# A change to a kernel

A Trainium2 kernel in raw Bass. Each change is traced through the code before it is run; then its result is given, and at the end why.

## The inputs

From the reference program:

~~~python
D_MODEL = 1024
BATCH = 1
SEQ = 2048
DEPTH = 1
MEM_LEN = 256
N_MIXERS = 2
CHUNK = 64
NORM_EPS = 1e-6
GLA_HEADS = 4
GLA_DK = (D_MODEL // 2) // GLA_HEADS
GLA_DV = D_MODEL // GLA_HEADS
GLA_GATE_RANK = 16
GLA_TAU = 16.0
HGRN_EXPAND = 128
HGRN_HEADS = D_MODEL // HGRN_EXPAND
HGRN_DF = HGRN_EXPAND
HGRN_FDIM = HGRN_HEADS * HGRN_DF
HGRN_DI = D_MODEL // HGRN_HEADS
XA_HEADS = 4
XA_DH = 128
XA_DIM = XA_HEADS * XA_DH
MLP_HIDDEN = 4 * D_MODEL
MIX_OUT_DIM = D_MODEL + XA_DIM
GLA_SPLITS = (GLA_HEADS * GLA_DK, GLA_HEADS * GLA_DK, GLA_HEADS * GLA_DV, GLA_GATE_RANK, D_MODEL, XA_DIM)
HGRN_SPLITS = (HGRN_FDIM, HGRN_FDIM, D_MODEL, D_MODEL, XA_DIM)
GLA_IN_DIM = sum(GLA_SPLITS)
HGRN_IN_DIM = sum(HGRN_SPLITS)
kernel_name = "hybrid_gla_hgrn2_memxattn_sqrelu"
_drawn_inputs = setup_inputs
def setup_inputs(seed: int = 0) -> dict:
    key = jax.random.key(seed)
    ks = jax.random.split(key, 20)
    n_gla = len(range(0, DEPTH, N_MIXERS))
    n_hgrn = len(range(1, DEPTH, N_MIXERS))
    f32 = jnp.float32
    def w(k, shape, fan_in):
        return jax.random.normal(k, shape, f32) * (fan_in ** -0.5)
    def gain(k, shape):
        return 1.0 + 0.02 * jax.random.normal(k, shape, f32)
    return {
        "x": jax.random.normal(ks[0], (BATCH, SEQ, D_MODEL), f32),
        "mem": jax.random.normal(ks[1], (BATCH, MEM_LEN, D_MODEL), f32),
        "norm_mix": gain(ks[2], (DEPTH, D_MODEL)),
        "norm_mem": gain(ks[3], (DEPTH, D_MODEL)),
        "w_kv": w(ks[4], (DEPTH, D_MODEL, 2 * XA_DIM), D_MODEL),
        "w_out": w(ks[5], (DEPTH, MIX_OUT_DIM, D_MODEL), MIX_OUT_DIM),
        "norm_mlp": gain(ks[6], (DEPTH, D_MODEL)),
        "w_up": w(ks[7], (DEPTH, D_MODEL, MLP_HIDDEN), D_MODEL),
        "w_down": w(ks[8], (DEPTH, MLP_HIDDEN, D_MODEL), MLP_HIDDEN),
        "gla_w_in": w(ks[9], (n_gla, D_MODEL, GLA_IN_DIM), D_MODEL),
        "gla_w_gate2": w(ks[10], (n_gla, GLA_GATE_RANK, GLA_HEADS * GLA_DK), GLA_GATE_RANK),
        "gla_b_gate": 0.1 * jax.random.normal(ks[11], (n_gla, GLA_HEADS * GLA_DK), f32),
        "gla_out_gain": gain(ks[12], (n_gla, GLA_DV)),
        "hgrn_w_in": w(ks[13], (n_hgrn, D_MODEL, HGRN_IN_DIM), D_MODEL),
        "hgrn_lower_bounds": 0.1 * jax.random.normal(ks[14], (DEPTH, HGRN_FDIM), f32),
        "hgrn_out_gain": gain(ks[15], (n_hgrn, HGRN_DI)),
        "final_norm": gain(ks[16], (D_MODEL,)),
    }
def setup_inputs(seed=0):
    import zlib
    import numpy as np
    out = dict(_drawn_inputs(seed))
    spreads = {}
    factors = {'norm_mix': 2.81,
     'norm_mem': 8.0,
     'norm_mlp': 9.997,
     'gla_out_gain': 18.874,
     'final_norm': 8.103}
    for name, (base, spread) in spreads.items():
        noise = np.random.default_rng([zlib.crc32(name.encode()), seed]).standard_normal(out[name].shape)
        drawn = base * np.exp(spread * noise) if base else spread * noise
        out[name] = __import__('jax').numpy.asarray(drawn.astype(out[name].dtype))
    for name, factor in factors.items():
        out[name] = (out[name] * factor).astype(out[name].dtype)
    return out
~~~

## The kernel

This version passes the check below. Parts that the changes do not touch are left out, as marked.

~~~python
from contextlib import ExitStack
import numpy as np
import concourse.bass as bass
from concourse import mybir
F32 = mybir.dt.float32
F32R = mybir.dt.float32r
BF16 = mybir.dt.bfloat16
U8 = mybir.dt.uint8
ALU = mybir.AluOpType
ACT = mybir.ActivationFunctionType
AX_X = mybir.AxisListType.X
P = 128
# ... lines 13 to 48 left out
CHUNK = 2048
FCOLS = CHUNK // KD
KG = 4
# ... lines 52 to 55 left out
UPS = HIDDEN // FCOLS
GROUPS = 4
DEPTH = UPS // GROUPS
NEXT_X = 15
RING = DEPTH + 1
# ... lines 61 to 77 left out
MLP = []
for _g in range(GROUPS):
    _first = 0 if _g == 0 else DEPTH * _g + 1
    MLP += [("up", c) for c in range(_first, min(DEPTH * (_g + 1) + 1, UPS))]
    MLP += [("down", _g, j) for j in range(len(PRODUCTS))]
LAST_UP = MLP.index(("up", UPS - 1))
PLAIN_UPS = 4
LATE_UPS = UPS - PLAIN_UPS
LATE_RING = DEPTH
LATE_UP_A = (("M1", A11, 0), ("M2", A12, 1), ("M6", S2, 2), ("M5", S1, 3))
LATE_UP_B = (("M7", S3, 1), ("M3", S4, 0), ("M4", A22, 2))
LATE_MLP = []
for _g in range(GROUPS):
    for _c in range(DEPTH * _g, DEPTH * (_g + 1)):
        LATE_MLP += [("up", _c)] if _c < PLAIN_UPS else [("up a", _c), ("up b", _c)]
    LATE_MLP += [("down", _g, j) for j in range(len(PRODUCTS))]
LATE_LAST_UP = LATE_MLP.index(("up b", UPS - 1))
X_SQUARES = {("down", 1, 1): 0, ("down", 1, 5): 1, ("down", 2, 1): 2, ("down", 2, 5): 3}
X_LOADS = {("down", 1, 0): 0, ("down", 1, 4): 1, ("down", 2, 0): 2, ("down", 2, 4): 3}
def late_bank(c, name):
    return {"M2": 6, "M5": 1, "M3": 1}.get(name, 7 if c % 2 else 0)
# ... lines 99 to 104 stand in the diff
class Signal:
    def __init__(self, sem, before, per_block, step=1, first=None, second=None):
        self.sem, self.before, self.per_block, self.step = sem, before, per_block, step
        self.first = per_block if first is None else first
        self.second = per_block if second is None else second
    def at(self, n, k):
        ahead = sum((self.first, self.second, self.per_block)[min(m, 2)] for m in range(n))
        return self.sem, (ahead + self.before + k + 1) * self.step
    def early(self, k):
        return self.sem, (k + 1) * self.step
def is_mixed(parts):
    return len(parts) == 2 and parts[0][:2] != parts[1][:2]
class UseOrder:
    def __init__(self, uses):
        self.count = [0] * 8
        self.place = {}
        for bank, name in uses:
# ... lines 122 to 133 left out
def block_uses(plain):
# ... lines 135 to 174 left out
    for what in MLP if plain else LATE_MLP:
# ... lines 176 to 239 left out
class Layout:
    def __init__(self, out_chunks, plain):
        self.mlp = C_OUT + out_chunks
        self.steps = MLP if plain else LATE_MLP
# ... lines 244 to 248 left out
def build(nc, x, mem, norm_mix, norm_mem, w_kv, w_out, norm_mlp, w_up, w_down, w_in, w_gate2, b_gate,
          out_gain, final_norm, rung_masks, identity, scan_mask, x_columns, mem_columns, w_mix, w_out_mix, w_up_mix, out):
    with ExitStack() as ctx:
        def sb(name, shape, dt=F32):
            return ctx.enter_context(nc.sbuf_tensor(name, shape, dt))
        def sem(name):
            return ctx.enter_context(nc.semaphore(name))
# ... lines 256 to 312 left out
        with ExitStack() as mlp:
# ... lines 314 to 318 left out
            u_parts = mlp.enter_context(nc.sbuf_tensor("u_parts", [P, 8, HALF], F32))
# ... lines 320 to 345 left out
        with ExitStack() as mix:
            mix.enter_context(nc.sbuf_tensor("before_y_rows", [P, 47 * 256], F32))
            over_y_and_state = mix.enter_context(nc.sbuf_tensor("over_y_and_state", [P, 4, 512], F32))
# ... lines 349 to 369 left out
        mix_slots = [over_y_and_state[:], sr[:, 4:8, :], u_parts[:].rearrange("p (b x) t -> p b (x t)", b=4)]
        mix_slots += [xin[:, 2 * s:2 * s + 2, :].rearrange("p t (b c) -> p (t b) c", b=2) for s in range(2)]
        mix_slots += [late_rows[:]]
# ... lines 373 to 456 left out
        part_loaded = [Signal(sem(f"part_loaded{s}"), 0, sum(is_mixed(parts) for parts in OUT_PIECES[s::2]), 16, 0)
                       for s in range(2)]
        y_hi_ready = Signal(sem("y_hi_ready"), 0, len(Y_LOWS), 1, 2 * TILES)
        mix_ready = Signal(sem("mix_ready"), 0, len(Y_LOWS), 1, 2 * TILES)
        y_sum_ready = Signal(sem("y_sum_ready"), 0, 4, 1, 0)
        y_sum_hi_ready = Signal(sem("y_sum_hi_ready"), 0, 4, 1, 0)
        y_sum_lo_ready = Signal(sem("y_sum_lo_ready"), 0, 4, 1, 0)
        mem_sum_step = Signal(sem("mem_sum_step"), 0, 4, 1, 0)
        mem_sum_hi_ready = Signal(sem("mem_sum_hi_ready"), 0, 4, 1, 0)
        mem_sum_lo_ready = Signal(sem("mem_sum_lo_ready"), 0, 4, 1, 0)
        square_ready = Signal(sem("square_ready"), 0, 2 * PLAIN_UPS, 1, 2 * UPS)
        relu_ready = Signal(sem("relu_ready"), 0, LATE_UPS, 1, 0)
        body_ready = Signal(sem("body_ready"), 0, LATE_UPS, 1, 0)
        corner_ready = Signal(sem("corner_ready"), 0, LATE_UPS, 1, 0)
        s12_sum_ready = Signal(sem("s12_sum_ready"), 0, 2, 1, 0)
        s34_sum_ready = Signal(sem("s34_sum_ready"), 0, 2, 1, 0)
        s_hi_ready = Signal(sem("s_hi_ready"), 0, 4, 1, 0)
# ... lines 474 to 479 stand in the diff
        u_hi_ready = Signal(sem("u_hi_ready"), 0, 2 * UPS)
        u_ready = Signal(sem("u_ready"), 2, 2 * UPS)
        sums_order = (S1, S2, S4, S3)
        mix_loaded = [sem(f"mix_loaded{s}") for s in range(6)]
        mix_made = sem("mix_made")
        mix_stored = [sem(f"mix_stored{s}") for s in range(6)]
        out_ready = Signal(sem("out_ready"), 0, TILES)
        dve_step = sem("dve_step")
        def bank_count(n, name, more):
            uses = layout(n).uses
            bank, index = uses.place[name]
            ahead = FIRST.uses.count[bank] + (n - 1) * OTHERS.uses.count[bank] if n else 0
            return bank, EARLY.count[bank] + ahead + index + more
        def full(n, name):
            bank, count = bank_count(n, name, 1)
            return bank_full[bank], count
        def empty(n, name):
# ... lines 497 to 536 left out
        win, wout, wup, wdown, wkv = rows(w_in), rows(w_out), rows(w_up), rows(w_down), rows(w_kv)
# ... lines 538 to 561 left out
        def mix_slot(j):
            if j >= MIX_STEPS:
                return (4, 4, 4, 0, 5, 1)[j - MIX_STEPS]
            return j % 3 if j < MIX_EARLY else 3 + j % 2
        def mix_uses(j):
            return sum(mix_slot(before) == mix_slot(j) for before in range(j))
        def slot_uses(slot, n):
            return sum(mix_slot(j) == slot for j in range(MIX_STEPS + (OUT_MIX if n else 0)))
        def mlp_source(s):
            if MLP[s][0] == "up":
                return wup[:, :, FCOLS * MLP[s][1]:FCOLS * (MLP[s][1] + 1)], KD
            g, operand = MLP[s][1], PRODUCTS[MLP[s][2]][2]
            if operand >= T1:
                return w_mix[:, g, operand - T1, :, :], DEPTH
            row, col = {B11: (0, 0), B21: (1, 0), B22: (1, 1)}[operand]
            return wdown[:, 2 * DEPTH * g + row:2 * DEPTH * (g + 1):2, 512 * col:512 * (col + 1)], DEPTH
        def late_weights(s):
            what = LATE_MLP[s]
            if what[0] == "up":
                return wup[:, :, FCOLS * what[1]:FCOLS * (what[1] + 1)], KD
            g, operand = what[1], PRODUCTS[what[2]][2]
            if operand >= T1:
                return w_mix[:, g, operand - T1, :, :], DEPTH
            row, col = {B11: (0, 0), B21: (1, 0), B22: (1, 1)}[operand]
            return wdown[:, 2 * DEPTH * g + row:2 * DEPTH * (g + 1):2, 512 * col:512 * (col + 1)], DEPTH
# ... lines 587 to 594 left out
        def chunk_source(i):
            if i >= C_OUT:
                d, kg = (i - C_OUT) // 3, OUT_ORDER[(i - C_OUT) % 3]
                return wout[:, KG * kg:KG * (kg + 1), 512 * d:512 * (d + 1)]
            if C_V <= i < C_R:
                d, kg = divmod(i - C_V, 2)
                return win[:, KG * kg:KG * (kg + 1), COL_V + 512 * d:COL_V + 512 * (d + 1)]
            start = max(s for s in first_cols if s <= i)
            col = first_cols[start] + FCOLS * (i - start)
            return win[:, :, col:col + FCOLS]
        def as_kblocks(tensor, slot, kblocks):
            return tensor[:, slot, :].rearrange("p (k c) -> p k c", k=kblocks)
        block = ctx.enter_context(nc.Block())
        @block.sync
        def _(sp):
            def load(n, i, source, kblocks):
                sp.wait_ge(*hi_split.at(n, last_piece(i - 2)))
# ... lines 612 to 619 stand in the diff
                    load(n, i, *late_weights(s))
                    return
                c, first = what[1], what[0] == "up a"
                sp.wait_ge(*hi_split.at(n, last_piece(i - 2)))
                sp.wait_ge(*lo_split.at(n, last_piece(i - 2)))
                cols, to = wup[:, :, FCOLS * c:FCOLS * (c + 1)], raw[:, i % 2, :]
                if first:
                    sp.dma_start(to[:, 0:1024].rearrange("p (k c) -> p k c", k=KD), cols[:, :, 0:P])\
                        .then_inc(up_part_loaded[i % 2].sem, 16)
                    sp.dma_start(to[:, 1024:2048].rearrange("p (e x) -> p e x", e=2), w_up_mix[:, c - PLAIN_UPS, 0:2, :])\
                        .then_inc(raw_loaded[i % 2].sem, 16)
                else:
                    sp.dma_start(to[:, 0:512].rearrange("p (k c) -> p k c", k=KG), cols[:, KG:KD, P:2 * P])\
                        .then_inc(up_part_loaded[i % 2].sem, 16)
                    sp.dma_start(to[:, 512:1536].rearrange("p (e x) -> p e x", e=2), w_up_mix[:, c - PLAIN_UPS, 2:4, :])\
                        .then_inc(raw_loaded[i % 2].sem, 16)
            def load_x_row(n, t, x_next):
                if t == 0:
                    sp.wait_ge(*s_lo_ready.at(n, 3))
                else:
                    sp.wait_ge(*ssq_ready.at(n, TILES + t - 1))
                sp.dma_start(tail[:], x_tiles[:, x_next + t, :]).then_inc(x_row_loaded.sem, 16)
            def load_next_columns(n, x_col):
                for p in range(KD // 2):
                    sp.dma_start(next_x[:, 2 * p:2 * p + 2, :], x_cols[:, 2 * p:2 * p + 2, x_col:x_col + BLOCK])                        .then_inc(columns_loaded[p].sem, 16)
            def mix_load(j):
                slot = mix_slot(j)
                if mix_uses(j):
                    sp.wait_ge(mix_stored[slot], 16 * mix_uses(j))
                to = mix_slots[slot].rearrange("p (k d) c -> p k (d c)", k=2)
                if j < MIX_STEPS:
                    source = wdown[:, 2 * j:2 * j + 2, :]
                else:
                    k = j - MIX_STEPS
                    first, step = (k, KG) if k < KG else (KD + k - KG, 2)
                    source = wout[:, first:first + step + 1:step, :]
                sp.dma_start(to, source).then_inc(mix_loaded[slot], 16)
            def mix_store(j):
                slot = mix_slot(j)
                sp.wait_ge(mix_made, j + 1)
                to = w_mix[:, j // DEPTH, :, j % DEPTH, :] if j < MIX_STEPS else w_out_mix[:, :, j - MIX_STEPS, :]
                sp.dma_start(to, mix_slots[slot]).then_inc(mix_stored[slot], 16)
            mix_work = {1: [(mix_load, 2)], 3: [(mix_store, 0), (mix_load, 3)], 4: [(mix_store, 1), (mix_load, 4)],
                        5: [(mix_store, 2), (mix_load, 5)], 6: [(mix_store, 3)], 7: [(mix_store, 4)],
                        8: [(mix_store, 5)], C_OUT + 3: [(mix_load, 6), (mix_load, 7)],
                        C_OUT + 5: [(mix_store, 6), (mix_load, 8)], FIRST.mlp: [(mix_store, 7), (mix_load, 9)],
                        FIRST.mlp + 2: [(mix_store, 8), (mix_load, 10)], FIRST.mlp + 3: [(mix_store, 9), (mix_load, 11)],
# ... lines 667 to 691 left out
            def load_block(n, x_row, x_next, x_col, out_row, first):
                c_mlp, chunks = enter_block(n)
                for i in range(1, c_mlp):
                    if i == C_OUT and not first:
                        for slot in (4, 0, 5, 1):
                            sp.wait_ge(mix_stored[slot], 16 * slot_uses(slot, n))
# ... lines 698 to 701 left out
                    if i == 2 and not first:
                        for t in range(TILES):
                            store_out(n, out_row, t)
                    if n == 1 and i == 2:
                        sp.wait_ge(*weights_used.at(n, -1))
                    if n == 1 and i == 3:
                        sp.wait_ge(*out_stored.at(n, -1))
                    if n == 1:
                        for work, j in out_mix_work.get(i, ()):
                            work(j)
                    if i == C_OUT + (3 if first else 5):
                        sp.wait_ge(*read(n, ("oT", TILES - 1, 1)))
                        sp.dma_start(xres[:, :, :], x_tiles[:, x_row:x_row + TILES, :])\
                            .then_inc(xres_loaded.sem, 16)
                    if first:
                        for work, j in mix_work.get(i, ()):
                            work(j)
# ... lines 719 to 725 stand in the diff
                        if s == LATE_LAST_UP + 3 and n < BLOCKS - 1:
                            sp.wait_ge(*weights_used.at(n, last_piece(c_mlp + LATE_LAST_UP)))
                            load_next_columns(n, x_col)
                for s in range(len(MLP)) if first else ():
                    if s == NEXT_X:
                        sp.wait_ge(*weights_used.at(n, last_piece(c_mlp - 1)))
                        for slot in range(3, 5):
                            sp.wait_ge(mix_stored[slot], 16 * slot_uses(slot, n))
                        sp.dma_start(xin[:, :, :], x_tiles[:, x_next:x_next + TILES, :])\
                            .then_inc(xin_loaded.sem, 16)
                    if MLP[s] == ("down", 0, 0):
                        for slot in range(3):
                            sp.wait_ge(mix_stored[slot], 16 * slot_uses(slot, n))
                    if s and MLP[s][0] == "down" and MLP[s - 1][0] == "up" and MLP[s][1] < GROUPS - 1:
                        for slot in range(3, 5):
                            made = sum(mix_slot(j) == slot for j in range(DEPTH * (MLP[s][1] + 1)))
# ... lines 742 to 760 stand in the diff
                    load(n, chunks, chunk_source(0), KD)
            def load_kv(i):
                if i >= 2:
                    sp.wait_ge(*hi_split.early(last_piece(i - 2)))
                    sp.wait_ge(*lo_split.early(last_piece(i - 2)))
                sp.dma_start(as_kblocks(raw, i % 2, KD), wkv[:, :, FCOLS * i:FCOLS * (i + 1)])\
                    .then_inc(raw_loaded[i % 2].sem, 16)
            for p, landed in enumerate((first_half_loaded, raw_loaded[0].sem)):
                at = slice(p * KD // 2, (p + 1) * KD // 2)
                sp.dma_start(memory[:, at, :], mem_cols[:, at, :]).then_inc(memory_loaded[p], 16)
                sp.dma_start(as_kblocks(raw, 0, KD)[:, at, :], wkv[:, at, 0:FCOLS]).then_inc(landed, 16)
            load_kv(1)
            sp.dma_start(wg_raw, win[:, :, COL_G:COL_G + RANK]).then_inc(wg_loaded, 16)
            sp.dma_start(xin[:, 0:2, :], x_tiles[:, 0:2, :]).then_inc(first_x_loaded, 16)
            load_kv(2)
            sp.dma_start(xin[:, 2:4, :], x_tiles[:, 2:4, :]).then_inc(xin_loaded.sem, 16)
            load_kv(3)
            sp.dma_start(xres[:, 0:MT, :], mem_tiles).then_inc(mem_loaded, 16)
            load(0, 0, chunk_source(0), KD)
            for tile, source in [(scanm[:], scan_mask), (masks[:], rung_masks), (gain_o[:], out_gain),
                                 (gate_bias[:], b_gate), (gain_mlp[:], norm_mlp)]:
                sp.dma_start(tile, source).then_inc(consts_loaded, 16)
# ... lines 783 to 896 left out
        def _(act):
# ... lines 898 to 924 left out
            def square(which, t, source, n=None):
# ... lines 926 to 931 left out
                nc.scalar.activation(junk[:, t % 2, :], source[:, t, :], ACT.Square, accum_out=ssq[:, which, t:t + 1])\
                    .then_inc(ssq_ready.sem, 1)
            for tile, source in [(ident, identity), (gain_mem, norm_mem), (gain_mix, norm_mix)]:
                act.dma_start(tile[:], source).then_inc(first_consts_loaded, 16)
# ... lines 936 to 987 left out
            for n in range(BLOCKS):
# ... lines 989 to 1224 left out
                def u_high(c, sums):
# ... lines 1226 to 1229 left out
                    else:
                        if n and c >= PLAIN_UPS:
                            act.wait_ge(*body_ready.at(n, c - PLAIN_UPS))
# ... lines 1233 to 1250 left out
                act.wait_ge(mix_stored[2], 16 * slot_uses(2, n))
                def late_split_hi(s, piece):
                    i, what = c_mlp + s, LATE_MLP[s]
                    apart = what[0] in ("up a", "up b")
                    if apart and piece == 0:
                        act.wait_ge(*up_part_loaded[i % 2].at(n, late_parts_before(s)))
                    if piece == 0 and what[0] != "up a" or apart and piece == 1:
                        act.wait_ge(*raw_loaded[i % 2].at(n, i // 2))
                    act.wait_ge(*weights_used.at(n, PIECES * (i - 2) + piece))
                    at = late_columns(s, piece)
                    nc.scalar.activation(w_hi[:, i % 2, at], raw[:, i % 2, at], ACT.Copy).then_inc(hi_split.sem, 1)
                def s_high(e):
                    if e == S4:
                        act.wait_ge(*weights_used.at(n, last_piece(c_mlp + PLAIN_UPS - 1)))
# ... lines 1265 to 1267 left out
                def keep_part(c, name):
                    e = {"M1": 0, "M6": 1, "M5": 2}[name]
                    if c > PLAIN_UPS:
                        act.wait_ge(*relu_ready.at(n, c - 1 - PLAIN_UPS))
# ... lines 1272 to 1294 left out
                def late_body(c):
                    act.wait_ge(*relu_ready.at(n, c - PLAIN_UPS))
                    nc.scalar.activation(u_parts[:, 0:3, :], u_parts[:, 0:3, :], ACT.Square).then_inc(body_ready.sem, 1)
                def plain_up(s, c):
# ... lines 1299 to 1302 left out
                    else:
                        late_split_hi(s + 1, 0)
                        late_split_hi(s + 1, 1)
                    if c:
                        finish_u(c - 1)
                    relu_square(c, 0)
                    for e in {1: (S1,), 2: (S3,), 3: (S2,)}.get(c, ()):
                        s_high(e)
                def late_up(s, c):
                    ahead = c - 1 if c % DEPTH else None
                    if ahead is not None:
                        late_body(ahead)
                        corner(ahead)
                    keep_part(c, "M1")
                    if ahead is not None:
                        u_high(ahead, False)
                    late_split_hi(s + 1, 0)
                    late_split_hi(s + 1, 1)
                    keep_part(c, "M6")
                    if ahead is not None:
                        u_high(ahead, True)
# ... lines 1324 to 1331 stand in the diff
                    if j == 0:
                        if c < PLAIN_UPS:
                            relu_square(c, 1)
# ... lines 1335 to 1346 stand in the diff
                        late_split_hi(s + 1, 0)
                        late_split_hi(s + 1, 1)
                    elif n < BLOCKS - 1:
                        split_hi(n, c_mlp + s + 1)
                    if (g, j) == (0, 2):
                        s_high(S4)
                    if ("down", g, j) in X_SQUARES and n < BLOCKS - 1:
                        x_square(X_SQUARES["down", g, j])
                    if g < GROUPS - 1:
                        return
                    if j == 0 and n < BLOCKS - 1:
                        act.wait_ge(*full(n, "next rstd"))
                        nc.scalar.activation(rstd_rows, bank("next rstd"), ACT.Copy)\
                            .then_inc(bank_read[bank_of("next rstd")], 1)
                    for k in NEXT_X_TILES.get(j, ()) if n < BLOCKS - 1 else ():
                        next_x_high(k)
                    if j == len(PRODUCTS) - 1:
# ... lines 1364 to 1379 left out
                def first_mlp():
                    for s, what in enumerate(MLP):
                        i = c_mlp + s + 1
                        after_up = MLP[s - 1][1] if s and MLP[s - 1][0] == "up" else None
                        if what[0] == "up":
                            if after_up is not None:
                                relu_square(after_up, 1)
                            if MLP[s + 1][0] == "up":
# ... lines 1388 to 1431 left out
        def _(dve):
            steps = [0]
            def link(ins):
                steps[0] += 1
                ins.then_inc(dve_step, 1)
                dve.wait_ge(dve_step, steps[0])
# ... lines 1438 to 1444 left out
            def mix_sums(n, i):
                steps = mix_behind.get((n, i), ())
                for j in steps if isinstance(steps, tuple) else (steps,):
                    slot = mix_slots[mix_slot(j)]
                    dve.wait_ge(mix_loaded[mix_slot(j)], 16 * (mix_uses(j) + 1))
                    link(nc.vector.tensor_tensor(slot[:, 0, :], slot[:, 1, :], slot[:, 0, :], ALU.subtract))
                    nc.vector.tensor_tensor(slot[:, 1, :], slot[:, 3, :], slot[:, 1, :], ALU.subtract)
                    link(nc.vector.tensor_tensor(slot[:, 3, :], slot[:, 3, :], slot[:, 0, :], ALU.subtract))
                    nc.vector.tensor_tensor(slot[:, 2, :], slot[:, 2, :], slot[:, 3, :], ALU.subtract)\
# ... lines 1454 to 1475 left out
            def scale_tile(which, t, source, to):
                nc.vector.tensor_scalar(to[:, t, :], source[:, t, :], rstd[:, which, t:t + 1], None,
# ... lines 1478 to 1539 left out
            for n in range(BLOCKS):
# ... lines 1541 to 1548 left out
                def attention_top(t):
                    for p in range(2):
                        dve.wait_ge(*full(n, ("score", t, p)))
                        link(nc.vector.reduce_max(top[:, t, 2 * p:2 * p + 2],
# ... lines 1553 to 1555 left out
                def attention_norm(t):
                    for p in range(2):
                        dve.wait_ge(*read(n, ("score", t, p)))
                        link(nc.vector.reciprocal(rden[:, t, 2 * p:2 * p + 2], den[:, t, 2 * p:2 * p + 2]))
# ... lines 1560 to 1608 left out
                def silu(f):
                    name, row = ("r", f), scratch[:, f % 2, :]
                    if f == HEADS:
                        dve.wait_ge(mix_stored[1], 16 * slot_uses(1, n))
                    dve.wait_ge(*gate_tanh_ready.at(n, f))
                    link(nc.vector.tensor_scalar(row, row, 1.0, half_gain_o[:, f % 2:f % 2 + 1], ALU.add, ALU.mult))
                    nc.vector.tensor_tensor(sr[:, f, :], bank(name), row, ALU.mult)\
                        .then_inc(bank_read[bank_of(name)], 1)
                def take_rung(c, rung):
# ... lines 1618 to 1620 left out
                    for p in range(2):
                        dve.wait_ge(*full(n, ("rung", c, rung, p)))
                        if p == 0:
                            link(nc.vector.nop())
                    if rung == NEAR:
                        mask = masks[:, (RUNGS - 1) * COLS:].unsqueeze(1).broadcast_to([P, 2, ODD])
                        for p, (to, source) in enumerate(pairs):
                            link(nc.vector.tensor_tensor(to, source[:, :, 0:P],
                                                         ident[:].unsqueeze(1).broadcast_to([P, 2, P]), ALU.mult))
                            nc.vector.copy_predicated(odd(to), mask, source[:, :, P:COLS])\
# ... lines 1631 to 1633 left out
                    for kind, (first, count, col) in enumerate(KINDS):
# ... lines 1635 to 1637 left out
                        for p, (to, source) in enumerate(pairs):
                            ins = nc.vector.copy_predicated(spans(to, w, first, count), mask, kind_cols(source, w, kind))
                            if kind == len(KINDS) - 1:
                                ins.then_inc(bank_read[bank_of(("rung", c, rung, p))], 1)
                            elif p == 1:
                                link(ins)
# ... lines 1644 to 1649 left out
                def gate_sums(h):
                    dve.wait_ge(*soft_ready.at(n, h))
                    link(nc.vector.scalar_tensor_tensor(out=soft[:, h, :], in0=b_[:, h, :], scalar=0.0,
# ... lines 1653 to 1673 left out
                def update_state(c):
                    dve.wait_ge(*chunk_decay_ready.at(n, c))
                    if c == 0:
                        dve.wait_ge(mix_stored[0], 16 * slot_uses(0, n))
# ... lines 1678 to 1737 left out
                if n:
                    dve.wait_ge(mix_stored[5], 16 * slot_uses(5, n))
# ... lines 1740 to 1804 left out
                def norm_scale(which, t, source, to):
                    dve.wait_ge(*rstd_ready.at(n, which * TILES + t))
                    scale_tile(which, t, source, to)
# ... lines 1808 to 1888 left out
                def u_sums(c):
                    a1, b1, b2, a2, s1, s2, s3, s4 = (u_parts[:, e, :] for e in range(8))
                    if n and c >= PLAIN_UPS:
                        dve.wait_ge(*body_ready.at(n, c - PLAIN_UPS))
                        dve.wait_ge(*corner_ready.at(n, c - PLAIN_UPS))
                    else:
                        for f in range(2):
                            dve.wait_ge(*square_ready.at(n, 2 * c + f))
                    link(nc.vector.tensor_tensor(s1, a2, b2, ALU.add))
                    nc.vector.tensor_tensor(s3, a1, a2, ALU.subtract)
                    link(nc.vector.tensor_tensor(s2, s1, a1, ALU.subtract))
                    nc.vector.tensor_tensor(s4, b1, s2, ALU.subtract).then_inc(sums_ready.sem, 1)
                def u_low(c, sums):
                    dve.wait_ge(*u_hi_ready.at(n, 2 * c + sums))
                    if sums:
                        dve.wait_ge(*sums_ready.at(n, c))
                        at, source = slice(3, 7), u_parts[:, 4:8, :]
                    else:
                        at, source = slice(0, 3), u_parts[:, 0:3, :]
                    nc.vector.tensor_tensor(u_lo[:, c % ring(n), at, :], source, u_hi[:, c % ring(n), at, :].bitcast(F32),
                                            ALU.subtract).then_inc(u_ready.sem, 1)
                def add_down(g, j):
                    name, _, _, _, _, (row, col) = PRODUCTS[j]
                    for pair in range(2):
                        if name == "M3":
                            dve.wait_ge(*read(n, ("down", g, "M6", pair)))
                        add_out(("down", g, name, pair), 2 * row + pair, slice(512 * col, 512 * (col + 1)))
                def next_x_low(k):
                    dve.wait_ge(*hi_part.at(n, 2 * TILES + KD + k))
                    nc.vector.scalar_tensor_tensor(
                        out=h_lo[:, k, :], in0=next_x[:, k, :], scalar=gain_mix[:, k:k + 1],
# ... lines 1920 to 1938 stand in the diff
                        after_up = MLP[s - 1][1] if s and MLP[s - 1][0] == "up" else None
                        if what[0] == "up":
                            if s and MLP[s - 1][0] == "down":
                                add_down(*MLP[s - 1][1:])
                            if after_up is not None:
                                u_sums(after_up)
                            if MLP[s + 1][0] == "up":
                                split_lo(n, i)
# ... lines 1947 to 1956 stand in the diff
                        held = g == GROUPS - 1 and j == 1
                        if j and not held:
                            add_down(g, j - 1)
                        if j == len(PRODUCTS) - 1:
                            split_lo(n, i)
                        else:
                            split_lo_piece(n, i, 0)
                            if after_up is not None:
                                u_sums(after_up)
                            if held:
                                add_down(g, j - 1)
                            split_lo_piece(n, i, 1)
                        if after_up is not None:
                            u_low(after_up, False)
# ... lines 1971 to 1976 stand in the diff
                            for k in NEXT_X_TILES.get(j, ()):
                                next_x_low(k)
                            if j == len(PRODUCTS) - 1:
                                for t in range(2):
                                    norm_ms(2, t)
                def late_split_lo(s, piece):
                    i, what = c_mlp + s, LATE_MLP[s]
                    dve.wait_ge(*hi_split.at(n, PIECES * i + piece))
                    at = late_columns(s, piece)
                    nc.vector.tensor_tensor(w_lo[:, i % 2, at], raw[:, i % 2, at], w_hi[:, i % 2, at].bitcast(F32),
                                            ALU.subtract).then_inc(lo_split.sem, 1)
                def h_sums(step):
                    a11_hi, a11_lo = (e[:, 0:KG, early_h].bitcast(F32) for e in (h_hi, h_lo))
                    a21_hi, a21_lo = (e[:, 0:KG, late_h].bitcast(F32) for e in (h_hi, h_lo))
                    a12_hi, a12_lo = (e[:, KG:KD, early_h].bitcast(F32) for e in (h_hi, h_lo))
                    a22_hi, a22_lo = (e[:, KG:KD, late_h].bitcast(F32) for e in (h_hi, h_lo))
                    if step == 0:
# ... lines 1994 to 1996 left out
                        link(nc.vector.tensor_tensor(s1_part[:], a21_lo, a22_lo, ALU.add))
                        nc.vector.tensor_tensor(s1_sum[:], s1_sum[:], s1_part[:], ALU.add).then_inc(s12_sum_ready.sem, 1)
                    elif step == 1:
                        nc.vector.tensor_tensor(s3_sum[:], a11_hi, a21_hi, ALU.subtract)
                        link(nc.vector.tensor_tensor(s3_part[:], a11_lo, a21_lo, ALU.subtract))
                        nc.vector.tensor_tensor(s3_sum[:], s3_sum[:], s3_part[:], ALU.add).then_inc(s34_sum_ready.sem, 1)
                    elif step == 2:
                        dve.wait_ge(*s12_sum_ready.at(n, 0))
                        link(nc.vector.tensor_tensor(s2_sum[:], s1_sum[:], a11_hi, ALU.subtract))
                        nc.vector.tensor_tensor(s2_sum[:], s2_sum[:], a11_lo, ALU.subtract).then_inc(s12_sum_ready.sem, 1)
                    else:
                        dve.wait_ge(*s12_sum_ready.at(n, 1))
                        link(nc.vector.tensor_tensor(s4_sum, a12_hi, s2_sum[:], ALU.subtract))
# ... lines 2010 to 2023 left out
                    nc.vector.tensor_tensor(c_parts[:, e, :], bank(("up", c, name))[:, 0:HALF], c_parts[:, e, :], ALU.add)\
                        .then_inc(bank_read[bank_of(("up", c, name))], 1)
                def plain_up(s, c):
                    if c:
                        u_sums(c - 1)
                    if LATE_MLP[s + 1][0] == "up":
                        split_lo(n, c_mlp + s + 1)
                    else:
                        late_split_lo(s + 1, 0)
                        late_split_lo(s + 1, 1)
                    if c:
                        u_low(c - 1, False)
                        u_low(c - 1, True)
                    h_sums(c)
                def late_up(s, c):
                    ahead = c - 1 if c % DEPTH else None
                    if LATE_MLP[s - 1][0] == "down":
                        add_down(*LATE_MLP[s - 1][1:])
                    else:
                        u_sums(ahead)
                    add_part(c, "M2")
                    late_split_lo(s + 1, 0)
                    late_split_lo(s + 1, 1)
                    if ahead is not None:
                        u_low(ahead, False)
                        u_low(ahead, True)
                    add_part(c, "M7")
# ... lines 2051 to 2070 stand in the diff
                    elif more:
                        late_split_lo(s + 1, 0)
                        late_split_lo(s + 1, 1)
                    elif n < BLOCKS - 1:
                        split_lo(n, c_mlp + s + 1)
                    if g == 0 and j in (1, 2, 3, 4):
                        s_low((S1, S3, S2, S4)[j - 1])
                    if j and ("down", g, j - 1) in X_SQUARES and n < BLOCKS - 1:
                        norm_ms(1, X_SQUARES["down", g, j - 1])
                    if g < GROUPS - 1:
                        return
                    for k in NEXT_X_TILES.get(j, ()) if n < BLOCKS - 1 else ():
                        next_x_low(k)
                    if j == len(PRODUCTS) - 1:
                        for t in range(2):
                            norm_ms(2, t)
                def late_mlp():
                    for s, what in enumerate(LATE_MLP):
# ... lines 2089 to 2112 left out
                else:
# ... lines 2114 to 2121 left out
                    link(nc.vector.tensor_scalar(ms[:, 1, 2:4], ssq[:, 1, 2:4], 1.0 / D, EPS, ALU.mult, ALU.add))
# ... lines 2123 to 2138 left out
        def _(pe):
# ... lines 2140 to 2153 left out
            def feature_rows(slot, f, to, right, ready=None):
                wh, wl = as_kblocks(w_hi, slot, KD), as_kblocks(w_lo, slot, KD)
# ... lines 2156 to 2161 left out
            def token_rows(slot, to, left, start, stop):
                wh, wl = as_kblocks(w_hi, slot, KG), as_kblocks(w_lo, slot, KG)
# ... lines 2164 to 2166 left out
            def transposes(name, source, tiles, k):
                for t in range(tiles):
                    last = pe.transpose(banks[:, bank_of((name, k)), t * P:(t + 1) * P],
                                        source[:, t, k * P:(k + 1) * P], ident[:])
# ... lines 2171 to 2191 left out
            def memory_values(i, m):
# ... lines 2193 to 2197 left out
                for k in range(KD):
                    last = product(bank(("vm", m))[:, i * FCOLS:(i + 1) * FCOLS],
# ... lines 2200 to 2222 left out
            def pe_block(n):
# ... lines 2224 to 2540 left out
                def down_part(s, pair, steps):
                    _, g, j = mlp_steps[s]
                    name, operand, _, first_bank, begins, _ = PRODUCTS[j]
                    wh, wl = as_kblocks(w_hi, (c_mlp + s) % 2, DEPTH), as_kblocks(w_lo, (c_mlp + s) % 2, DEPTH)
# ... lines 2545 to 2547 left out
                    for k in steps:
                        c = DEPTH * g + k
                        pe.wait_ge(*u_ready.at(n, 2 * c + (operand >= S1)))
                        last = product(to, (u_hi[:, c % ring(n), operand, at], u_lo[:, c % ring(n), operand, at]),
                                       (wh[:, k, :], wl[:, k, :]), begins and k == 0, k == DEPTH - 1, not begins)
                    if steps[-1] == DEPTH - 1:
# ... lines 2554 to 2581 left out
                def late_products(s, c, *names):
                    part = LATE_UP_A if mlp_steps[s][0] == "up a" else LATE_UP_B
                    for name, operand, col in part:
                        if name not in names:
                            continue
                        slot, begins = (c_mlp + s) % 2, name in ("M1", "M2", "M5")
                        if c == PLAIN_UPS and operand >= S1:
# ... lines 2589 to 2592 left out
                        for k in range(KG):
                            at = slice(col * 512 + k * P, col * 512 + (k + 1) * P)
                            last = product(to, (w_hi[:, slot, at], w_lo[:, slot, at]), (high[:, k, :], low[:, k, :]),
# ... lines 2596 to 2664 left out
def kernel(**inputs):
# ... lines 2666 to 2684 left out
    w_mix = nc.dram_tensor("w_mix", (P, GROUPS, 4, DEPTH, 512), F32, kind="Internal").ap()
    w_out_mix = nc.dram_tensor("w_out_mix", (P, 4, OUT_MIX, 512), F32, kind="Internal").ap()
    w_up_mix = nc.dram_tensor("w_up_mix", (P, LATE_UPS, 4, 512), F32, kind="Internal").ap()
    build(nc, *args, w_mix, w_out_mix, w_up_mix, out)
    r = run_bass_kernel_spmd(nc, [arrays], core_ids=[0])
    return r.results[0]["out"].reshape(1, SEQ, D)
~~~

## The check

Each version is built for the chip and then run in the instruction-level simulator with its race detector on. The run must end, and the outputs must be finite and agree with the reference within bounds. A version can fail by a data race, a semaphore race, a deadlock, NaN or inf, wrong values, a read of memory that it has not written, or a refusal by the build. The simulator fills memory that was never written with NaN and refuses most reads of bytes that still belong to an earlier tile. The race detector takes semaphore waits and drains, with what follows from them, as order. Queue order serves between TensorE's matmuls and transposes, except in the row-tile case below; on another engine it does not order a compute instruction's write after an earlier compute instruction's read, whatever the distance. It also counts as data races, when nothing orders them, two engines on one PSUM bank and 32-partition quadrant, reads included; two matmuls from different row tiles of one tiling mode into one bank and quadrant; and two Pool instructions in which different Q7 cores both read or both write the same 16 partitions, the cores being counted from each operand's start partition. A wait on an engine's compute instruction covers its earlier compute instructions. Most reads of SBUF or PSUM bytes last written under another tensor's name are refused, padding included.

## Change 1, to the kernel above

~~~diff
--- before.py
+++ after.py
@@ -99,6 +99,8 @@
 PIECES = 2
 MIX_STEPS = UPS
 OUT_MIX = 6
+UP_STEP_LOAD = 33
+UP_STEP = MIX_STEPS + 3
 NEXT_X_TILES = {3: (0, 1), 4: (2, 3), 5: (4, 5), 6: (6, 7)}
 MIX_EARLY = 6
 STEPS = 2 * (C_OUT - C_V)
@@ -474,6 +476,9 @@
         s_lo_ready = Signal(sem("s_lo_ready"), 0, 4, 1, 0)
         x_row_loaded = Signal(sem("x_row_loaded"), 0, TILES, 16, 0)
         up_mix_made = sem("up_mix_made")
+        up_step_loaded = sem("up_step_loaded")
+        up_step_made = sem("up_step_made")
+        up_step_stored = sem("up_step_stored")
         up_mix_stored = sem("up_mix_stored")
         up_part_loaded = [Signal(sem(f"up_part_loaded{s}"), 0, LATE_UPS, 16, 0) for s in range(2)]
         sums_ready = Signal(sem("sums_ready"), 0, UPS)
@@ -612,8 +617,19 @@
                 sp.wait_ge(*lo_split.at(n, last_piece(i - 2)))
                 sp.dma_start(as_kblocks(raw, i % 2, kblocks), source).then_inc(raw_loaded[i % 2].sem, 16)
             def up_mix_store(c):
+                sp.wait_ge(up_mix_made, c - PLAIN_UPS)
                 sp.dma_start(w_up_mix[:, c - PLAIN_UPS, 0:2, :], up_mix_t2_t1).then_inc(up_mix_stored, 16)
                 sp.dma_start(w_up_mix[:, c - PLAIN_UPS, 2:4, :], up_mix_t3_t4).then_inc(up_mix_stored, 16)
+            def up_step_load():
+                sp.wait_ge(mix_stored[4], 16 * mix_uses(UP_STEP))
+                c = PLAIN_UPS
+                for e in range(4):
+                    source = wup[:, KG * (e // 2):KG * (e // 2 + 1), FCOLS * c + P * (e % 2):FCOLS * c + P * (e % 2 + 1)]
+                    sp.dma_start(mix_slots[4][:, e, :].rearrange("p (k c) -> p k c", k=KG), source).then_inc(up_step_loaded, 16)
+            def up_step_store():
+                sp.wait_ge(up_step_made, 1)
+                sp.dma_start(w_up_mix[:, 0, 1:4, :], mix_slots[4][:, 0:3, :]).then_inc(up_step_stored, 16)
+                sp.dma_start(w_up_mix[:, 0, 0:1, :], mix_slots[4][:, 3:4, :]).then_inc(up_step_stored, 16)
             def load_late(n, s):
                 i, what = OTHERS.mlp + s, LATE_MLP[s]
                 if what[0] not in ("up a", "up b"):
@@ -719,7 +735,8 @@
                 if not first:
                     for s, what in enumerate(LATE_MLP):
                         if what == ("up a", PLAIN_UPS) and n == 1:
-                            sp.wait_ge(up_mix_stored, 32 * LATE_UPS)
+                            sp.wait_ge(up_step_stored, 32)
+                            sp.wait_ge(up_mix_stored, 32 * (LATE_UPS - 1))
                         load_late(n, s)
                         if what in X_LOADS and n < BLOCKS - 1:
                             load_x_row(n, X_LOADS[what], x_next)
@@ -742,19 +759,21 @@
                             if made:
                                 sp.wait_ge(mix_stored[slot], 16 * made)
                     mixed = MLP[s - 2][1] if s >= 2 and MLP[s - 2][0] == "up" else 0
-                    if mixed >= PLAIN_UPS:
-                        sp.wait_ge(up_mix_made, mixed - PLAIN_UPS + 1)
+                    if mixed > PLAIN_UPS:
+                        up_mix_store(mixed)
                     load(n, c_mlp + s, *mlp_source(s))
-                    if mixed >= PLAIN_UPS:
-                        up_mix_store(mixed)
                     if s == 22:
                         sp.wait_ge(*ssq_ready.at(n, 2 * TILES - 1))
                     for work, j in mix_work.get(c_mlp + s, ()):
                         work(j)
+                    if s == UP_STEP_LOAD:
+                        up_step_load()
+                    if s == UP_STEP_LOAD + 3:
+                        up_step_store()
                     if s == LAST_UP + 3:
                         sp.wait_ge(*weights_used.at(n, last_piece(c_mlp + LAST_UP)))
                         load_next_columns(n, x_col)
-                        sp.wait_ge(up_mix_stored, 32 * LATE_UPS)
+                        sp.wait_ge(up_mix_stored, 32 * (LATE_UPS - 1))
                         sp.dma_start(gain_fin[:], final_norm.rearrange("(a d) -> a d", a=1).broadcast_to([P, D]))\
                             .then_inc(gain_fin_loaded, 16)
                 if n < BLOCKS - 1:
@@ -1324,8 +1343,6 @@
                     keep_part(c, "M5")
                     late_split_hi(s + 2, 0)
                     late_split_hi(s + 2, 1)
-                    if c % DEPTH == DEPTH - 1:
-                        late_split_hi(s + 3, 0)
                     late_relu(c)
                 def late_down(s, g, j):
                     c, more = DEPTH * g + DEPTH - 1, s + 1 < len(LATE_MLP)
@@ -1335,12 +1352,11 @@
                         else:
                             late_body(c)
                             corner(c)
-                        if c < PLAIN_UPS:
-                            late_split_hi(s + 1, 0)
+                        late_split_hi(s + 1, 0)
                         late_split_hi(s + 1, 1)
                         u_high(c, False)
+                        late_split_hi(s + 2, 0)
                         u_high(c, True)
-                        late_split_hi(s + 2, 0)
                     elif j == 1:
                         late_split_hi(s + 1, 1)
                     elif more:
@@ -1920,19 +1936,27 @@
                         in1=h_hi[:, k, :].bitcast(F32), op0=ALU.mult, op1=ALU.subtract)\
                         .then_inc(h_low_ready.sem, 1)
                 def up_mix(s):
-                    if s >= len(MLP) or MLP[s][0] != "up" or MLP[s][1] < PLAIN_UPS:
+                    if s >= len(MLP) or MLP[s][0] != "up" or MLP[s][1] <= PLAIN_UPS:
                         return
                     i, c = c_mlp + s, MLP[s][1]
                     w = as_kblocks(raw, i % 2, KD)
                     b11, b12, b21, b22 = (w[:, KG * r:KG * (r + 1), P * f:P * (f + 1)] for r in range(2) for f in range(2))
                     t2, t1, t3, t4 = (e[:, j, :].rearrange("p (k c) -> p k c", k=KG)
                                       for e in (up_mix_t2_t1, up_mix_t3_t4) for j in range(2))
-                    if c > PLAIN_UPS:
-                        dve.wait_ge(up_mix_stored, 32 * (c - PLAIN_UPS))
+                    if c > PLAIN_UPS + 1:
+                        dve.wait_ge(up_mix_stored, 32 * (c - PLAIN_UPS - 1))
                     link(nc.vector.tensor_tensor(t1, b12, b11, ALU.subtract))
                     nc.vector.tensor_tensor(t3, b22, b12, ALU.subtract)
                     link(nc.vector.tensor_tensor(t2, b22, t1, ALU.subtract))
                     nc.vector.tensor_tensor(t4, b21, t2, ALU.subtract).then_inc(up_mix_made, 1)
+                def up_step():
+                    slot = mix_slots[4]
+                    dve.wait_ge(up_step_loaded, 64)
+                    link(nc.vector.tensor_tensor(slot[:, 0, :], slot[:, 1, :], slot[:, 0, :], ALU.subtract))
+                    nc.vector.tensor_tensor(slot[:, 1, :], slot[:, 3, :], slot[:, 1, :], ALU.subtract)
+                    link(nc.vector.tensor_tensor(slot[:, 3, :], slot[:, 3, :], slot[:, 0, :], ALU.subtract))
+                    nc.vector.tensor_tensor(slot[:, 2, :], slot[:, 2, :], slot[:, 3, :], ALU.subtract)\
+                        .then_inc(up_step_made, 1)
                 def first_mlp():
                     for s, what in enumerate(MLP):
                         i = c_mlp + s + 1
@@ -1947,10 +1971,10 @@
                             else:
                                 split_lo_piece(n, i, 0)
                                 split_lo_piece(n, i, 1)
-                            up_mix(s + 1)
                             if after_up is not None:
                                 u_low(after_up, False)
                                 u_low(after_up, True)
+                            up_mix(s + 1)
                             mix_sums(n, i)
                             continue
                         g, j = what[1:]
@@ -1971,6 +1995,8 @@
                             u_low(after_up, True)
                         up_mix(s + 1)
                         mix_sums(n, i)
+                        if s == UP_STEP_LOAD + 2:
+                            up_step()
                         if g == 1 and 2 <= j < 2 + TILES:
                             norm_ms(1, j - 2)
                         if g == GROUPS - 1:
@@ -2051,20 +2077,17 @@
                     late_split_lo(s + 2, 0)
                     add_part(c, "M3")
                     late_split_lo(s + 2, 1)
-                    if c % DEPTH == DEPTH - 1:
-                        late_split_lo(s + 3, 0)
                 def late_down(s, g, j):
                     c, more = DEPTH * g + DEPTH - 1, s + 1 < len(LATE_MLP)
                     if j >= 2:
                         add_down(g, j - 1)
                     if j == 0:
-                        u_sums(c)
-                        if c < PLAIN_UPS:
-                            late_split_lo(s + 1, 0)
+                        late_split_lo(s + 1, 0)
                         late_split_lo(s + 1, 1)
                         u_low(c, False)
+                        u_sums(c)
+                        late_split_lo(s + 2, 0)
                         u_low(c, True)
-                        late_split_lo(s + 2, 0)
                     elif j == 1:
                         add_down(g, 0)
                         late_split_lo(s + 1, 1)
~~~

### Trace

1. The diff, hunk by hunk.
 - Constants: `UP_STEP_LOAD = 33`, `UP_STEP = MIX_STEPS + 3`.
 - Semaphores: `up_step_loaded`, `up_step_made` and `up_step_stored` are new.
 - Sync helpers: `up_mix_store` gains a wait on `up_mix_made`. New `up_step_load` and `up_step_store` use `mix_slots[4]` (half of `xin`) and `w_up_mix[:, 0]`.
 - Late load: the wait becomes `up_step_stored` 32 and `up_mix_stored` `32 * (LATE_UPS - 1)`.
 - First-block sync loop: `up_mix_store(mixed)` now precedes the load and skips c = 4. The step load is issued at s = 33 and the step store at s = 36.
 - ACT and DVE late paths: `late_split_*(s + 3, 0)` goes, and the order in `late_down` j = 0 changes.
 - DVE first path: `up_mix` skips c = 4 and its counts shift by one. `up_step` is defined, `up_mix` moves after `u_low`, and a call of `up_step` is added.

2. Step numbers of `MLP`. `FCOLS` is 2048 / 8 = 256 with 8 k-blocks, so `UPS` = 4096 / 256 = 16 and `DEPTH` = 4. `PRODUCTS` is not printed. The operands named are B11, B21, B22 and four T's, and the M names run from M1 to M7, so there are seven products.
 - Group 0: ups 0-4 at s = 0-4, downs at 5-11.
 - Group 1: ups 5-8 at s = 12-15, downs at 16-22.
 - Group 2: ups 9-12 at s = 23-26, downs at 27-33.
 - Group 3: ups 13-15 at s = 34-36, downs at 37-43.
 - Hence `LAST_UP` = 36. `s == 22` as the last down of group 1 and `NEXT_X = 15` as its last up fit this numbering.

3. `up_mix` counts. c = 5 makes value 1, and c = 15 makes 11. SP's `sp.wait_ge(up_mix_made, c - PLAIN_UPS)` asks 1 for c = 5 and 11 for c = 15. DVE's `32 * (c - PLAIN_UPS - 1)` asks 32 for c = 6, the two stores of c = 5. The final total is 11 * 32 = 352, which is `32 * (LATE_UPS - 1)`. The counts agree.

4. Does moving `up_mix` after `u_low` let `raw` be overwritten while it is read? The chunk of c at step s shares its raw slot with chunk s + 2. At that step `mixed` is c, and `up_mix_store(mixed)` waits for `up_mix_made` before `load`. For c = 4 nothing reads raw beyond the splits, which `load` waits on. Closed by the new wait inside `up_mix_store`.

5. Can that wait and DVE's wait form a cycle? For c = 6 at s = 13, `up_mix` runs at DVE step 12 and needs the store of c = 5. SP issues that store at s = 14, before the load of chunk 14, needing only `up_mix_made` 1. Loading chunk 13 before it needs the splits of chunk 11, done at DVE step 10. No cycle arises here.

6. `up_step_load` waits `mix_stored[4]` for `16 * mix_uses(UP_STEP)`. `mix_slot(19)` is `(4, 4, 4, 0, 5, 1)[3]` = 0, so `mix_uses(19)` counts slot 0 users below 19: j = 0 and j = 3, giving 2. The wait is for 32, though slot 4 has five users (7, 9, 11, 13, 15), which needs 80. Is the load too early? At s = 15 SP already ran `sp.wait_ge(mix_stored[slot], 16 * slot_uses(slot, n))` for slots 3 and 4, which is 80 on slot 4. The weak count does no harm at s = 33.

7. The same bytes are `xin[:, 2:4]`, reloaded at s = 15 with the next x rows. SP waits at s = 22 for `ssq_ready` at `2 * TILES - 1`, and ACT's `Square` instructions feed that count. The printed lines thus put the row squares before s = 33. Any other reader of `xin` is in lines left out.

8. Shapes and algebra. Slot 4 is [P, 4, 512], and four loads of 4 x 128 fill its quarters with b11, b12, b21, b22, 64 increments in all. `up_step` would leave t1 in 0, t3 in 1, t2 in 3 and t4 in 2. The store sends 0:3 to 1:4 and 3 to 0, giving t2, t1, t3, t4, the order that `up_mix_store` uses. The two linked subtractions order the in-place reads. The body is sound if it runs.

9. Does it run? The only call is in `first_mlp`:
 `if s == UP_STEP_LOAD + 2:` / `up_step()`.
 The condition is s = 35. By step 2, `MLP[35]` is `("up", 14)`. Earlier in the same loop body, the branch `if what[0] == "up":` ends with `up_mix(s + 1)`, `mix_sums(n, i)`, `continue`. The call stands after `g, j = what[1:]`, at the loop body's own level, so only down steps reach it. Down steps near it are 33 and 37. At s = 35 the loop leaves through `continue`, so no trip calls `up_step()`.

10. Could another call exist? `up_step` is a new name local to this engine's function. The only printed use is that one, and the diff shows every added line. The semaphore `up_step_made` is likewise new and is incremented only by `.then_inc(up_step_made, 1)` in its body. Its value stays 0.

11. Consequence on SP. At s = 33 `up_step_load` issues four DMAs, and `up_step_loaded` reaches 64 unread. At s = 36, after loading chunk 36, `up_step_store` meets `sp.wait_ge(up_step_made, 1)`. It can never be met. SP's following loads, chunks 37 to 43, are never issued. The splits of chunk 37 wait on `raw_loaded`, and ACT, DVE and PE then wait for the splits. The Trainium skill's hang page lists an unsatisfiable set of semaphore waits as a usual cause of such a hang.

12. Remaining places. In the late path, j = 0 now splits s + 1 piece 0 for every c, replacing the removed `s + 3` splits, so each piece is still made once. `u_sums` moves after `u_low(c, False)`, while `u_low(c, True)` still follows it and waits on `sums_ready`. That code belongs to n >= 1, beyond the stop of block 0.

13. Weighing. The count in step 6 is wrong but covered. The stop in step 11 holds on every schedule, in block 0, before the reordered late code runs. No earlier race shows in the printed lines. The forecast is a hang: SP waits for ever on `up_step_made`.

Verdict before the run: it deadlocks (chance of passing: 3 in 100).

### Result

The version deadlocked.

~~~text
DeadlockException: Deadlock detected!
simulate(): machine quiescent with 9 timeline(s) still parked — deadlock:
  Core 0: SP is stuck at I-361 (DMACopy, kernel.py:631): up_step_made (Sem194) is 0 and must be >= 1. Nothing found on this core adds to it.
  Core 0: ACT is stuck at I-2770 (EventSemaphore, just before kernel.py:926): raw_loaded1 (Sem117) is 480 and must be >= 496. SP I-368 (DMACopy, kernel.py:618) would add 16, but comes 5 instructions after I-361, where SP is stuck; 126 more instructions would add to it.
  Core 0: PE is stuck at I-15508 (EventSemaphore, just before kernel.py:2171): hi_split (Sem118) is 122 and must be >= 123. ACT I-2771 (Activation, kernel.py:926) would add 1, but comes 1 instruction after I-2770, where ACT is stuck; 445 more instructions would add to it.
  Core 0: PL is stuck at I-1483 (EventSemaphore, just before kernel.py:902): bank_read1 (Sem109) is 33 and must be >= 35. ACT I-2788 (Activation, kernel.py:1240) would add 1, but comes 11 instructions after I-2770, where ACT is stuck; 138 more instructions would add to it.
  Core 0: DVE is stuck at I-7592 (TensorTensor, kernel.py:1948): up_mix_stored (Sem196) is 288 and must be >= 320. SP I-364 (DMACopy, kernel.py:621) would add 16, but comes 2 instructions after I-361, where SP is stuck; 3 more instructions would add to it.
~~~

## Trying a fix

Steps 9 to 11 found it: `up_step_made` stays 0. DVE's 288 of 320 is `up_mix(36)`, needing c = 14's stores behind that wait, so the call must precede it. Step 6's slot 0 count and the slot's unguarded release after `up_step_store` are mended too.

~~~diff
--- before.py
+++ after.py
@@ -101,5 +101,4 @@
 OUT_MIX = 6
 UP_STEP_LOAD = 33
-UP_STEP = MIX_STEPS + 3
 NEXT_X_TILES = {3: (0, 1), 4: (2, 3), 5: (4, 5), 6: (6, 7)}
 MIX_EARLY = 6
@@ -622,5 +621,7 @@
                 sp.dma_start(w_up_mix[:, c - PLAIN_UPS, 2:4, :], up_mix_t3_t4).then_inc(up_mix_stored, 16)
             def up_step_load():
-                sp.wait_ge(mix_stored[4], 16 * mix_uses(UP_STEP))
+                stores = sum(work is mix_store and mix_slot(j) == 4 for i in mix_work if i <= FIRST.mlp + UP_STEP_LOAD
+                             for work, j in mix_work[i])
+                sp.wait_ge(mix_stored[4], 16 * stores)
                 c = PLAIN_UPS
                 for e in range(4):
@@ -775,4 +776,5 @@
                         load_next_columns(n, x_col)
                         sp.wait_ge(up_mix_stored, 32 * (LATE_UPS - 1))
+                        sp.wait_ge(up_step_stored, 32)
                         sp.dma_start(gain_fin[:], final_norm.rearrange("(a d) -> a d", a=1).broadcast_to([P, D]))\
                             .then_inc(gain_fin_loaded, 16)
@@ -1975,4 +1977,6 @@
                                 u_low(after_up, False)
                                 u_low(after_up, True)
+                            if s == UP_STEP_LOAD + 2:
+                                up_step()
                             up_mix(s + 1)
                             mix_sums(n, i)
@@ -1996,6 +2000,4 @@
                         up_mix(s + 1)
                         mix_sums(n, i)
-                        if s == UP_STEP_LOAD + 2:
-                            up_step()
                         if g == 1 and 2 <= j < 2 + TILES:
                             norm_ms(1, j - 2)
~~~

At s = 35 DVE needs chunk 36, which SP loads before the step store, and the four loads of s = 33; then `up_step` frees SP, whose s = 37 stores free `up_mix(36)`. The slot waits count only stores already issued, so they cannot hang. The risk left is the reordered late code, which the hang hid, and left-out readers of `xin`; likely neither fails. Chance of passing: 77 in 100.

The patched version passed the check.

The run confirms that the call is now reached and that block 0 and the reordered late code pass; it was not run on a chip. The patch cures the fault and gives up none of the change. "so the call must precede it" holds while the store stays at s = 36. "unguarded release" overlooks the existing wait at `("up a", PLAIN_UPS)`; an earlier reuse is a guess at left-out lines. Neither added slot wait was tested alone, and part of the `mix_work` that the first one counts is left out.

## Why change 1 failed

A wait for more than its semaphore holds can end only if an instruction that adds to that semaphore is built and is not itself behind that wait. The code and the message decide this. Before the change the c = 4 sums came from `up_mix(s + 1)`, which both branches of the loop reach. A chip would hang too, since the Trainium skill's hang page counts an unsatisfiable semaphore wait as a cause of hangs.

The trace in hindsight. Step 9 decided it, with step 10 ruling out another increment. One statement in step 11 is false: "ACT, DVE and PE then wait for the splits". DVE stands on `up_mix_stored` and ACT on `raw_loaded1`; of the three, only PE waits on `hi_split`. The root stop named there is right.

Step 6 is false in "slot 4 has five users": below position 19 the printed tuple also sends 16, 17 and 18 there, which makes eight, or 128. Whether those three run before s = 33 rests on left-out lines of `mix_work`, so "The weak count does no harm" was not shown. The patched version counts the stores listed up to that step instead.

Step 8 goes too far in "The two linked subtractions order the in-place reads": no wait stands between the second subtraction's read of `slot[:, 3, :]` and the third's write of it. `mix_sums` has the same order, and the check reported no race in either.

Step 7 left other readers of `xin` to omitted lines. The first run stopped in block 0 and did not test step 12; the patched version ran that late code and passed.

To carry over. When a call is tied to a step number in a loop with branches, work out which kind of step that number is and confirm the call is reached before trusting any wait on the semaphore it increments.
